# A change to a kernel

A Trainium2 kernel in raw Bass. Each change is traced through the code before it is run; then its result is given, and at the end why.

## The inputs

From the reference program:

~~~python
D_MODEL = 1024
BATCH = 1
SEQ = 512
DEPTH = 2
N_MIXERS = 2
HEAD_DIM = 64
N_Q_HEADS = D_MODEL // HEAD_DIM
N_KV_HEADS = N_Q_HEADS // 4
GROUP = N_Q_HEADS // N_KV_HEADS
ROT_DIM = HEAD_DIM // 4
ROPE_THETA = 500000.0
WINDOW = 128
BLOCK = 128
IDX_HEADS = 8
IDX_DIM = 64
IDX_ROT_DIM = IDX_DIM // 4
TOPK_MAX = 256
D_FF = 4 * D_MODEL
EPS = 1e-6
N_A = (DEPTH + 1) // 2
N_B = DEPTH // 2
QD = N_Q_HEADS * HEAD_DIM
KVD = N_KV_HEADS * HEAD_DIM
A_IN = QD + 2 * KVD
B_SPLITS = [QD, QD + KVD, QD + 2 * KVD, QD + 2 * KVD + IDX_HEADS * IDX_DIM,
            QD + 2 * KVD + IDX_HEADS * IDX_DIM + IDX_DIM]
B_IN = B_SPLITS[-1] + IDX_HEADS
kernel_name = "hybrid_swa_sink_dsa_trunk"
_drawn_inputs = setup_inputs
def setup_inputs(seed: int = 0) -> dict:
    key = jax.random.key(seed)
    ks = jax.random.split(key, 10)
    f32 = jnp.float32
    x = jax.random.normal(ks[0], (BATCH, SEQ, D_MODEL), f32)
    positions = jnp.broadcast_to(jnp.arange(SEQ, dtype=jnp.int32)[None, :], (BATCH, SEQ))
    norm_gains = 1.0 + 0.05 * jax.random.normal(ks[1], (DEPTH, 4, D_MODEL), f32)
    w_mlp_up = jax.random.normal(ks[2], (DEPTH, D_MODEL, D_FF), f32) * D_MODEL ** -0.5
    w_mlp_down = jax.random.normal(ks[3], (DEPTH, D_FF, D_MODEL), f32) * D_FF ** -0.5
    a_w_in = jax.random.normal(ks[4], (N_A, D_MODEL, A_IN), f32) * D_MODEL ** -0.5
    a_w_out = jax.random.normal(ks[5], (N_A, QD, D_MODEL), f32) * QD ** -0.5
    a_sinks = 0.5 * jax.random.normal(ks[6], (N_A, N_Q_HEADS), f32)
    b_w_in = jax.random.normal(ks[7], (N_B, D_MODEL, B_IN), f32) * D_MODEL ** -0.5
    b_w_out = jax.random.normal(ks[8], (N_B, QD, D_MODEL), f32) * QD ** -0.5
    return {"x": x, "positions": positions, "norm_gains": norm_gains,
            "w_mlp_up": w_mlp_up, "w_mlp_down": w_mlp_down,
            "a_w_in": a_w_in, "a_w_out": a_w_out, "a_sinks": a_sinks,
            "b_w_in": b_w_in, "b_w_out": b_w_out}
def setup_inputs(seed=0):
    import zlib
    import numpy as np
    out = dict(_drawn_inputs(seed))
    spreads = {}
    factors = {'a_sinks': 2.935}
    for name, (base, spread) in spreads.items():
        noise = np.random.default_rng([zlib.crc32(name.encode()), seed]).standard_normal(out[name].shape)
        drawn = base * np.exp(spread * noise) if base else spread * noise
        out[name] = __import__('jax').numpy.asarray(drawn.astype(out[name].dtype))
    for name, factor in factors.items():
        out[name] = (out[name] * factor).astype(out[name].dtype)
    return out
~~~

## The kernel

This version passes the check below. Parts that the changes do not touch are left out, as marked.

~~~python
import concourse.bass as bass
from concourse import mybir
from contextlib import ExitStack
P = 128
D, SEQ, DEPTH = 1024, 512, 2
NH, NKV, HD = 16, 4, 64
GROUP = NH // NKV
FF = 4 * D
IDX_HEADS, IDX_DIM = 8, 64
TOPK = min(256, SEQ // 4)
EPS = 1e-6
KT = D // P
NB = SEQ // P
# ... lines 14 to 19 left out
UNIT = 4 * 512
QUARTERS = 4
HID = FF // QUARTERS // P
UPS, PARTS, LAST = 4, 7, QUARTERS - 1
LAYER_TILES = 8 * QUARTERS + 8
KI_COLS = IDX_DIM + IDX_HEADS
# ... lines 26 to 30 left out
HALF = SEQ // 2
HALVES = (slice(0, HALF), slice(HALF, SEQ))
EVERY = slice(0, SEQ)
U = {"in0": 0, "out0": 6, "mlp0": 10, "qi": 51, "ki": 53, "in1": 54, "out1": 60, "mlp1": 64}
FIRSTS = {"in0": 0, "out0": 3, "mlp0": 5, "qi": 15, "ki": 16, "in1": 16, "out1": 19, "mlp1": 21}
PRODUCTS = (("A11", "B11"), ("S1", "T1"), ("S2", "T2"), ("S4", "B22"), ("A12", "B21"), ("S3", "T3"), ("A22", "T4"))
A_PLACE = (0, 1, 2, 3, 0, 1, 2)
# ... lines 38 to 46 left out
def down_unit(layer, n):
    return U[f"mlp{layer}"] + UPS + len(PHASE) * LAST + n
# ... lines 49 to 154 left out
def down_bank(layer, c, j):
    return ((j if c else j + 4) + 4 * layer) % 8
def blk(j):
    return slice(j * P, (j + 1) * P)
def hybrid_trunk(nc, x, positions, gains, w_up, w_down, a_in, a_out, sinks, b_in, b_out, consts, out):
# ... lines 160 to 162 left out
    with ctx:
# ... lines 164 to 174 left out
        def sem(name):
            return ctx.enter_context(nc.semaphore(name))
# ... lines 177 to 184 left out
        w_hi, w_lo = sb("w_hi", [2, UNIT], f32r), sb("w_lo", [2, UNIT], f32r)
# ... lines 186 to 189 left out
        s4 = at("s4", [4, HALF], f32, big + PARTS * 4096)
# ... lines 191 to 199 left out
        hid_a, hid_b = at("hid_a", [4, 2, HALF], f32, hid_at), at("hid_b", [4, 2, HALF], f32, hid_at + 8192)
        s3, tmp = at("s3", [4, HALF], f32, hid_at + 16384), at("tmp", [2, SEQ], f32, hid_at + 20480)
# ... lines 202 to 208 left out
        yg = sb("yg", [2, 512])
        waste = sb("waste", [D])
        G = sb("G", [D])
# ... lines 212 to 216 left out
        gT = sb("gT", [DEPTH * 4 * KT])
        rope_t, rope_u = at("rope_t", [8, ROT], f32, offset[0]), at("rope_u", [8, ROT], f32, offset[0] + 512)
        offset[0] += 1024
        small = sb("small", [192])
        top8 = sb("top8", [NB - 1, 8])
        wi = sb("wi", [NB, IDX_HEADS])
        g_rows = at("g_rows", [P], f32, yb_at)[0:DEPTH * 4 * KT, :]
        pos_i, pos_f = at("pos_i", [NB], i32, yb_at + 512), at("pos_f", [NB], f32, yb_at + 544)
        ang, turns, cos_arg = (at(name, [NB, HALF_ROT], f32, yb_at + 1024 + 128 * n) for n, name in enumerate(("ang", "turns", "cos_arg")))
        banks = [ctx.enter_context(nc.psum_tensor(f"bank{i}", [P, 512], f32)) for i in range(8)]
        own = band[:, P:2 * P]
        half_neg, eps4 = small[:, 0:4], small[:, 4:8]
        half_pi, ceiling = small[:, 8:9], small[:, 9:10]
        xs, xs_eps, rs_x = small[:, 12:16], small[:, 16:20], small[:, 20:24]
        msx, msx_sq, msx_eps = small[:, 24:28], small[:, 28:32], small[:, 32:36]
# ... lines 232 to 237 stand in the diff
                                                            sem("post_gain_in"))
        w_in = [sem(f"w_in{n}") for n in range(5)]
        w_hi_done, w_lo_done, first_half_done = sem("w_hi_done"), sem("w_lo_done"), sem("first_half_done")
        start_in, start_hi_done, start_lo_done = [sem(f"start_in{n}") for n in range(8)], sem("start_hi_done"), sem("start_lo_done")
        out_lo_done = sem("out_lo_done")
        gains_t, gains_out = sem("gains_t"), sem("gains_out")
        setup_v, setup_g, trig_v, trig = sem("setup_v"), sem("setup_g"), sem("trig_v"), sem("trig")
        h_t, h_hi, h_lo = sem("h_t"), sem("h_hi"), sem("h_lo")
        xs_done, xs_added, rs_x_done = sem("xs_done"), sem("xs_added"), sem("rs_x_done")
        d_done, kv_out, q_out, y_out = sem("d_done"), sem("kv_out"), sem("q_out"), sem("y_out")
        rope_v, k_roped, q_roped = sem("rope_v"), sem("k_roped"), sem("q_roped")
        k_t, k_hi_done, k_lo_done = sem("k_t"), sem("k_hi_done"), sem("k_lo_done")
        q_t, q_hi_done, q_lo_done = sem("q_t"), sem("q_hi_done"), sem("q_lo_done")
        ki_out, ki_tok_t, ki_tok_out, ki_roped, ki_twice_done = (sem("ki_out"), sem("ki_tok_t"), sem("ki_tok_out"),
                                                                 sem("ki_roped"), sem("ki_twice_done"))
        ki_t, ki_hi_done, ki_lo_done, wi_done = sem("ki_t"), sem("ki_hi_done"), sem("ki_lo_done"), sem("wi_done")
        idx_ready, idx_relu, idx_acc, top_v = sem("idx_ready"), sem("idx_relu"), sem("idx_acc"), sem("top_v")
        s_ready, s_masked, sink_put, exp_done = sem("s_ready"), sem("s_masked"), sem("sink_put"), sem("exp_done")
        inv_done, p_done = sem("inv_done"), sem("p_done")
        pt_ready, pt_out, pv_done = sem("pt_ready"), sem("pt_out"), sem("pv_done")
# ... lines 258 to 264 stand in the diff
        relu_done, half_used, hid_hi_done, hid_lo_done = sem("relu_done"), sem("half_used"), sem("hid_hi_done"), sem("hid_lo_done")
        s_made, t_made, s3_made, t3_made, acc_v = sem("s_made"), sem("t_made"), sem("s3_made"), sem("t3_made"), sem("acc_v")
        a_hi_done, a_lo_done, b_hi_done, b_lo_done = sem("a_hi_done"), sem("a_lo_done"), sem("b_hi_done"), sem("b_lo_done")
        out_in = sem("out_in")
        block = ctx.enter_context(nc.Block())
        def gain(layer, n, k):
            c = (layer * 4 + n) * KT + k
            return gT[:, c:c + 1]
        def in_reg(layer):
# ... lines 274 to 278 left out
        def w_place(u):
            name = stage_of(u)
            n = u - U[name]
            layer = 1 if u >= U["qi"] else 0
            if u == 2:
                return tuple(t[:, 4:8, :].rearrange("p k n -> p (k n)") for t in q_reg(0))
            if name[:3] == "out" and n >= 2:
                ks = slice(4 * n - 8, 4 * n - 4)
                return tuple(t[:, ks, :].rearrange("p k n -> p (k n)") for t in in_reg(layer))
            if name[:3] == "mlp" and n < 2:
                return tuple(t[:] for t in early[n])
            if name == "qi":
                return tuple(t[:] for t in early[1]) if n == 0 else (qi1_hi[:], qi1_lo[:])
            s = 1 if name == "ki" else u % 2
            return w_hi[:, s, :], w_lo[:, s, :]
        def half_no(u):
            layer = 1 if u >= U["qi"] else 0
            return (mlp_role(layer, u)[2] if stage_of(u)[:3] == "mlp" else u - U[stage_of(u)]) % 2
        def w_before(u):
# ... lines 298 to 301 left out
            if name == "qi":
                return U["mlp0"] + 1 if n == 0 else up_unit(0, LAST, 3)
            if name == "ki":
                return U["qi"] - 2
            if name == "in1" and n < 2:
                return U["ki"] if n else U["qi"] - 1
# ... lines 308 to 324 left out
                return tile_done, tile_no(layer, q + (what == "down"), 4 * (n // 2)) + 4
# ... lines 326 to 388 left out
        def hid_parts(layer, f):
            return tuple(hid_last[layer][f // 4][h][:, f % 4, :] for h in range(2))
        def a_of(name, a):
            ks = slice(2 * a, 2 * a + 2)
# ... lines 393 to 400 left out
        def y_of(j, c):
            return acc[:, ((0, 3) if j < 2 else (2, 1))[c], j % 2, :]
# ... lines 403 to 409 left out
        def q_place(t, layer, qn):
            c, j = divmod(qn if not layer else qn - 7, 4)
            ks = slice(4 * c, 4 * c + 4) if not layer else slice(4, 8) if c != 1 else slice(0, 4)
# ... lines 413 to 420 left out
        def _(sp):
# ... lines 422 to 444 left out
            def load_gain(norm):
# ... lines 446 to 450 left out
                sp.dma_start(G[:], v.broadcast_to([P, D])).then_inc(post_gain_in, 16)
# ... lines 452 to 537 left out
        def _(pool):
# ... lines 539 to 581 left out
            def normed(layer, n):
                N = 16 * layer + n
# ... lines 584 to 682 left out
        def _(act):
# ... lines 684 to 692 left out
            def split(u):
                whole = raw(RAW[u][0])
                name, n = stage_of(u), u - U[stage_of(u)]
                layer = 1 if u >= U["qi"] else 0
                w_h = w_place(u)[0]
                act.wait_ge(*loaded(u))
                if name[:3] == "mlp" and n < 2:
                    act.wait_ge(pt_ready, PT_AT[16 * (layer + 1)])
                elif u != 2:
                    act.wait_ge(*w_spent(w_before(u)))
                if name[:3] == "out" or name[:3] == "mlp" and mlp_role(layer, u)[0] == "down":
                    last = nc.scalar.activation(w_h, whole, ACT.Copy)
                elif name == "ki":
                    for k in range(KT):
                        cs = slice(k * KI_COLS, (k + 1) * KI_COLS)
                        last = nc.scalar.activation(w_h[:, cs], whole[:, cs], ACT.Copy, scale=gain(1, 0, k))
                else:
                    for k in range(4):
                        cs = slice(512 * k, 512 * k + 512)
                        last = nc.scalar.activation(w_h[:, cs], whole[:, cs], ACT.Copy,
                                                    scale=gain(layer, 2 if name[:3] == "mlp" else 0, 4 * half_no(u) + k))
                last.then_inc(w_hi_done, 1)
            def high(norm, j):
                layer = norm // 2
                for h in range(2):
                    act.wait_ge(h_t, h_no(norm, j, h) + 1)
                    bank = banks[t_bank(layer, ("h", norm, j, h))]
                    nc.scalar.activation(h_place(h_reg(norm)[0], j, h), bank[:].rearrange("p (k n) -> p k n", k=4),
                                         ACT.Copy).then_inc(h_hi, 1)
            squares = {"x": 0, "y": 0}
            waste_free = []
            def x_square(norm, j):
# ... lines 725 to 736 left out
                nc.scalar.activation(waste[:], X[:, j, :], ACT.Square, scale=1.0 / 32,
                                     accum_out=xs[:, j:j + 1]).then_inc(xs_done, 1)
            def y_square(norm, j, c):
                if waste_free:
                    act.wait_ge(*waste_free[-1])
                squares["y"] += 1
                waste_free.append((sq_done, squares["y"]))
                if norm % 2:
                    d = d_no(norm // 2, "out", c, j)
                    act.wait_ge(d_done, d + 1)
                    v = banks[d_bank(norm // 2, d)][:]
                else:
                    act.wait_ge(tile_out, LAYER_TILES * (norm // 2) - 8 + 4 * c + j + 1)
                    v = y_of(j, c)
                nc.scalar.activation(waste[:, 0:512], v, ACT.Square, scale=1.0 / 32, accum_out=sq[:, j, c:c + 1]).then_inc(sq_done, 1)
# ... lines 752 to 756 left out
            def q_scaled(layer, c, j):
# ... lines 758 to 766 left out
                else:
                    nc.scalar.activation(v.rearrange("p (r a c) -> p a r c", r=4, a=2), bank[:].rearrange("p (a r c) -> p a r c", a=2, r=4),
                                         ACT.Copy, scale=rs_x[:, j:j + 1]).then_inc(q_out, 1)
# ... lines 770 to 777 left out
            def relued(X_):
# ... lines 779 to 782 left out
                nc.scalar.activation(relu[:, X_ % 2, 0:W], banks[idx_bank(X_)][:, 0:W], ACT.Relu).then_inc(idx_relu, 1)
            def expo(layer, n, c):
                N = 16 * layer + n
# ... lines 786 to 791 left out
                nc.scalar.activation(v, v, ACT.Exp, bias=neg_max[:, N % 3, c:c + 1], scale=-1.0,
                                     accum_out=row_sum[:, N % 3, c:c + 1]).then_inc(exp_done, 1)
            def pt_copy(layer, K):
# ... lines 795 to 797 left out
                nc.scalar.activation(pt[:, K % PT_PLACES, :], banks[t_bank(layer, ("pt", K))][:], ACT.Copy).then_inc(pt_out, 1)
# ... lines 799 to 847 left out
            def relu_tile(layer, q, t):
                act.wait_ge(tile_done, tile_no(layer, q, t) + 1)
                if t >= 2 or q:
                    act.wait_ge(tile_out, tile_no(layer, q, t - 2) + 1)
                nc.scalar.activation(tmp[:, t % 2, :], banks[hid_bank(layer, q, t)][:], ACT.Relu).then_inc(relu_done, 1)
            def a_high(layer, q, i, a):
# ... lines 854 to 856 left out
                else:
                    act.wait_ge(tile_out, tile_no(layer, q, a if i == 0 and q == 0 else 2 * a + 1 if i == 0 else 7) + 1)
# ... lines 859 to 863 left out
            def b_high(layer, q, i, a):
# ... lines 865 to 871 left out
                nc.scalar.activation(half_of(w_hi[:, u % 2, :], a), b_of(name, a), ACT.Copy).then_inc(b_hi_done, 1)
            def up_split(layer, q, n, ks):
                u = up_unit(layer, q, n)
                act.wait_ge(*loaded(u))
                for k in ks:
                    cs = slice(512 * k, 512 * k + 512)
                    act.wait_ge(*row_free(u, k))
                    nc.scalar.activation(w_hi[:, u % 2, cs], raw(4)[:, cs], ACT.Copy,
                                         scale=gain(layer, 2, 4 * (n % 2) + k)).then_inc(up_hi_done, 1)
            def hid_high(layer, f):
                act.wait_ge(tile_out, tile_no(layer, LAST, f) + 1)
                for i in (4, 3) if f < 4 else (5, 6):
                    act.wait_ge(*part_used(layer, LAST - 1, i, 1))
                nc.scalar.activation(hid_parts(layer, f)[0], hid_tile(f), ACT.Copy).then_inc(hid_hi_done, 1)
            def mlp(layer):
# ... lines 887 to 941 left out
                for n in range(1, 4):
                    split(down_unit(layer, n))
                if not layer:
                    act.wait_ge(acc_v, PARTS)
                    split(U["qi"])
                for j in range(NB):
                    y_square(norm, j, 0)
            high(0, 0)
            act.wait_ge(gains_out, 1)
            start_split(0, (0, 1))
            high(0, 1)
# ... lines 953 to 957 left out
            nc.scalar.activation(sin_t[:, :, 0:HALF_ROT], ang[:], ACT.Sin, scale=-1.0).then_inc(trig, 1)
# ... lines 959 to 962 left out
            nc.scalar.activation(cos_t[:, :, 0:HALF_ROT], cos_arg[:], ACT.Sin, bias=half_pi, scale=-1.0).then_inc(trig, 1)
            nc.scalar.activation(cos_t[:, :, HALF_ROT:ROT], cos_arg[:], ACT.Sin, bias=half_pi, scale=-1.0).then_inc(trig, 1)
            kv_scaled(0, 0)
            high(0, 2)
            kv_scaled(0, 1)
            x_square(0, 2)
            high(0, 3)
# ... lines 970 to 978 left out
            q_scaled(0, 1, 1)
            k_high(0, 3)
            attention(0)
            split(10)
            y_square(1, 3, 0)
            split(11)
            y_square(1, 3, 1)
            high(1, 2)
            high(1, 3)
# ... lines 988 to 1001 stand in the diff
            split(U["ki"])
            x_square(2, 3)
            q_scaled(1, 0, 1)
            high(2, 3)
            q_high(1, 8)
            q_scaled(1, 0, 2)
            split(54)
            q_high(1, 9)
            act.wait_ge(d_done, d_no(1, "ki", 0, 0) + 1)
            nc.scalar.activation(ki_raw[0:KI_COLS, :], banks[d_bank(1, d_no(1, "ki", 0, 0))][0:KI_COLS, :], ACT.Copy).then_inc(ki_out, 1)
# ... lines 1012 to 1014 left out
            nc.scalar.activation(ki_hi[:], banks[t_bank(1, ("ki_back",))][:], ACT.Copy).then_inc(ki_hi_done, 1)
# ... lines 1016 to 1051 left out
            q_scaled(1, 2, 1)
            act.wait_ge(idx_acc, 24)
            attention(1)
            split(64)
            y_square(3, 3, 0)
            split(65)
            y_square(3, 3, 1)
            high(3, 2)
            high(3, 3)
# ... lines 1061 to 1068 stand in the diff
                for k in ks:
                    cs = slice(512 * k, 512 * k + 512)
# ... lines 1071 to 1077 stand in the diff
                w_h, w_l = w_place(u)
                dve.wait_ge(w_hi_done, hi_no(u))
                if name[:3] == "out" or name[:3] == "mlp" and mlp_role(layer, u)[0] == "down":
                    last = nc.vector.tensor_tensor(w_l, whole, w_h.bitcast(f32), ALU.subtract)
                elif name == "ki":
                    for k in range(KT):
                        cs = slice(k * KI_COLS, (k + 1) * KI_COLS)
# ... lines 1085 to 1096 stand in the diff
                    dve.wait_ge(h_hi, h_no(norm, j, h) + 1)
                    hi, lo = h_reg(norm)
                    bank = banks[t_bank(layer, ("h", norm, j, h))]
                    nc.vector.tensor_tensor(h_place(lo, j, h), bank[:].rearrange("p (k n) -> p k n", k=4),
                                            h_place(hi, j, h).bitcast(f32), ALU.subtract).then_inc(h_lo, 1)
            def k_low(layer, j):
                dve.wait_ge(k_hi_done, 4 * layer + j + 1)
                nc.vector.tensor_tensor(k_lo[:, :, blk(j)], banks[t_bank(layer, ("k", 4 * layer + j))][:, 0:256].rearrange(
                    "p (a n) -> p a n", a=2), k_hi[:, :, blk(j)].bitcast(f32), ALU.subtract).then_inc(k_lo_done, 1)
            def q_low(layer, qn):
                dve.wait_ge(q_hi_done, qn + 1)
                hi, lo = q_reg(layer)
                nc.vector.tensor_tensor(q_place(lo, layer, qn), banks[t_bank(layer, ("q", qn))][:].rearrange("p (r n) -> p r n", r=4),
                                        q_place(hi, layer, qn).bitcast(f32), ALU.subtract).then_inc(q_lo_done, 1)
            def out_gained(layer, j, c):
                norm = 2 * layer + 1
                dve.wait_ge(sq_done, 8 * (norm - 1) + 2 * j + c + 1)
                dve.wait_ge(post_gain_in, 16 * norm)
                if j >= 2:
                    dve.wait_ge(x_new, 8 * (norm - 1) + 2 * (j - 2) + c + 1)
# ... lines 1117 to 1126 stand in the diff
                if norm % 2 == 0:
                    dve.wait_ge(msx_v, 3 * (norm // 2))
                if norm > 1:
                    dve.wait_ge(rs_y_done, 4 * (norm - 2) + j + 1)
                nc.vector.scalar_tensor_tensor(out=sq_sum[:, js], in0=sq[:, j, 1:2], scalar=sq[:, j, 0:1], in1=(eps4 if norm % 2 else msx_eps)[:, js],
                                               op0=ALU.add, op1=ALU.add).then_inc(ms_done, 1)
            def x_update(norm, j):
                n = 4 * (norm - 1) + j
                dve.wait_ge(rs_y_done, n + 1)
                if norm % 2:
                    dve.wait_ge(y_out, 8 * (norm // 2) + 2 * j + 2)
                    parts = (yb[:, j % 2, 0:512], yb[:, j % 2, 512:1024])
# ... lines 1139 to 1145 stand in the diff
                    nc.vector.scalar_tensor_tensor(out=xv, in0=v, scalar=rs_y[:, j:j + 1], in1=xv, op0=ALU.mult,
                                                   op1=ALU.add).then_inc(x_new, 1)
            def masked(layer, n, es):
                N = 16 * layer + n
                p, i, rh = turn(layer, n)
                W = width(layer, i)
                mask = own if i == 0 else score[:, i - 1, 0:W] if layer else band[:]
                if es[0] == 0 and (n >= 3 or layer):
                    dve.wait_ge(pt_ready, PT_AT[N - 2])
                for e in es:
# ... lines 1156 to 1159 left out
                    src = banks[s_bank(layer, a)][:, 256 * rr:256 * rr + W] if W <= 256 else banks[s_bank(layer, a)][:, 0:W]
                    nc.vector.tensor_tensor_reduce(out=probs[:, N % 3, c, 0:W], in0=src, in1=mask, scale=-SCALE,
                                                   scalar=ceiling if layer else neg_sink[:, h:h + 1],
                                                   op0=ALU.add, op1=ALU.min, accum_out=neg_max[:, N % 3, c:c + 1]).then_inc(s_masked, 1)
            def inverse(layer, n):
                N = 16 * layer + n
                dve.wait_ge(exp_done, 4 * N + 4)
                nc.vector.reciprocal(inv_sum[:, N % 3, :], row_sum[:, N % 3, :]).then_inc(inv_done, 1)
            def o_low(layer, pair):
                p, i = PAIRS[layer][pair]
                hi, lo = (t[:, 4 * p:4 * p + 4, blk(i)] for t in q_reg(layer))
                dve.wait_ge(o_hi_done, 8 * layer + pair + 1)
                nc.vector.tensor_tensor(lo, banks[o_bank(layer, pair)][:].rearrange("p (r n) -> p r n", r=4),
                                        hi.bitcast(f32), ALU.subtract).then_inc(o_lo_done, 1)
            def attention(layer, others):
                norm = 2 * layer + 1
                pending = []
                for n in range(-1, 17):
# ... lines 1178 to 1189 left out
                    for j in H_TURN[layer].get(n, ()):
                        low(norm, j)
# ... lines 1192 to 1246 left out
            def top_mask(b):
                v = score[:, b - 1, 0:(b + 1) * P]
                nc.vector.tensor_scalar(v, v, TAKEN / 2, NEG, ALU.is_gt, ALU.mult).then_inc(top_v, 1)
                top_n[0] += 1
                top_wait()
            def accumulate(X_):
# ... lines 1253 to 1260 left out
                if h == 0:
                    nc.vector.tensor_scalar(v, relu[:, X_ % 2, 0:W], wi[:, b, h:h + 1], None, ALU.mult).then_inc(idx_acc, 1)
                else:
                    nc.vector.scalar_tensor_tensor(out=v, in0=relu[:, X_ % 2, 0:W], scalar=wi[:, b, h:h + 1], in1=v,
                                                   op0=ALU.mult, op1=ALU.add).then_inc(idx_acc, 1)
            def causal(b):
                dve.wait_ge(idx_acc, 8 * b)
                v = score[:, b - 1, b * P:(b + 1) * P]
                nc.vector.tensor_tensor(v, v, own, ALU.add).then_inc(top_v, 1)
                top_n[0] += 1
                top_wait()
            def squared(layer, q, t):
# ... lines 1273 to 1277 left out
                if q == 0 and t < 4:
                    m = 2 * (t % 2)
                    nc.vector.tensor_tensor(hid_a[:, m:m + 2, t // 2, :], tmp[:, t % 2, :].rearrange("p (a n) -> p a n", a=2),
                                            bank[:].rearrange("p (a n) -> p a n", a=2), ALU.mult).then_inc(tile_out, 1)
                else:
                    nc.vector.tensor_tensor(hid_tile(t), tmp[:, t % 2, :], bank[:], ALU.mult).then_inc(tile_out, 1)
            def a_low(layer, q, i, a):
                hi, lo = (v[:, 2 * a:2 * a + 2, :] for v in hid[layer][A_PLACE[i]])
                dve.wait_ge(a_hi_done, part_no(layer, q, i, a))
                nc.vector.tensor_tensor(lo, a_of(PRODUCTS[i][0], a), hi.bitcast(f32), ALU.subtract).then_inc(a_lo_done, 1)
            def b_low(layer, q, i, a):
                u = part_unit(layer, q, i)
                dve.wait_ge(b_hi_done, part_no(layer, q, i, a))
                nc.vector.tensor_tensor(half_of(w_lo[:, u % 2, :], a), b_of(PRODUCTS[i][1], a),
                                        half_of(w_hi[:, u % 2, :], a).bitcast(f32), ALU.subtract).then_inc(b_lo_done, 1)
            def hidden_sum(layer, q, name, a):
                if name == "S1":
                    dve.wait_ge(tile_out, tile_no(layer, q, 4 + 2 * a + 1) + 1)
# ... lines 1296 to 1323 left out
            def s3_sum(layer, q):
                for a in range(2):
                    dve.wait_ge(tile_out, tile_no(layer, q, 2 * a + 1 if q else 2 + a) + 1)
# ... lines 1327 to 1338 left out
            def taken(layer, q, i):
                for j in range(2):
# ... lines 1341 to 1345 left out
                    else:
                        dve.wait_ge(part_out, part_tile(layer, q - 1, i, j) + 1)
                        nc.vector.tensor_tensor(v, v, bank, ALU.add).then_inc(part_out, 1)
# ... lines 1349 to 1363 left out
            def hid_low(layer, f):
                hi, lo = hid_parts(layer, f)
                dve.wait_ge(hid_hi_done, 8 * layer + f + 1)
                nc.vector.tensor_tensor(lo, hid_tile(f), hi.bitcast(f32), ALU.subtract).then_inc(hid_lo_done, 1)
            def down(layer, c, j):
                v = y_of(j, c)
                dve.wait_ge(tile_done, tile_no(layer, QUARTERS, 4 * c + j) + 1)
                dve.wait_ge(acc_v, PARTS * layer + PARTS)
                nc.vector.tensor_tensor(v, v, banks[down_bank(layer, c, j)][:], ALU.add).then_inc(tile_out, 1)
            def mlp(layer):
# ... lines 1374 to 1390 left out
                for q in range(LAST):
# ... lines 1392 to 1450 left out
                    else:
                        split(down_unit(layer, 0))
                    taken(layer, q, 5)
                for f in range(4, 8):
                    hid_low(layer, f)
                taken(layer, LAST - 1, 6)
                split(down_unit(layer, 1))
                totals(layer)
                split(down_unit(layer, 2))
                for j in range(NB):
                    down(layer, 0, j)
                split(down_unit(layer, 3))
# ... lines 1463 to 1486 stand in the diff
                    low(2, 2)
                    x_update(2, 3)
                    split(U["ki"])
                    low(2, 3)
            nc.vector.memset(half_pi, PI / 2).then_inc(setup_v, 1)
            nc.vector.memset(ceiling, -NEG).then_inc(setup_v, 1)
            dve.wait_ge(gains_t, 1)
            nc.vector.tensor_copy(gT[:], banks[7][:, 0:DEPTH * 4 * KT]).then_inc(gains_out, 1)
            low(0, 0)
            dve.wait_ge(gains_out, 1)
            start_split(0, (0, 1))
            low(0, 1)
# ... lines 1499 to 1508 left out
            for j in range(NB):
                link(nc.vector.tensor_scalar(ang[:, j, :], inv_freq, pos_f[:, j:j + 1], None, ALU.mult))
            link(nc.vector.tensor_scalar(turns[:], ang[:], 1.0 / (2 * PI), ROUND, ALU.mult, ALU.add))
            link(nc.vector.tensor_scalar(turns[:], turns[:], -ROUND, None, ALU.add))
            for c in TWO_PI_PARTS:
                link(nc.vector.scalar_tensor_tensor(out=ang[:], in0=turns[:], scalar=-c, in1=ang[:], op0=ALU.mult, op1=ALU.add))
# ... lines 1515 to 1517 left out
            nc.vector.tensor_scalar(neg_sink, sink, -1.0, None, ALU.mult).then_inc(setup_v, 1)
            low(0, 2)
            low(0, 3)
# ... lines 1521 to 1537 left out
            nc.vector.tensor_tensor(ki_tok[:], banks[t_bank(1, ("ki_tok",))][:, 0:NB * KI_COLS].rearrange("p (j c) -> p j c", j=NB),
                                    rs_x.unsqueeze(2).broadcast_to([P, NB, KI_COLS]), ALU.mult).then_inc(ki_tok_out, 1)
            dve.wait_ge(ki_tok_out, 1)
            nc.vector.tensor_scalar(wi[:], ki_tok[:, :, IDX_DIM:KI_COLS], IDX_SCALE, None, ALU.mult).then_inc(wi_done, 1)
# ... lines 1542 to 1546 left out
            nc.vector.tensor_tensor(ki_lo[:], banks[t_bank(1, ("ki_back",))][:], ki_hi[:].bitcast(f32), ALU.subtract).then_inc(ki_lo_done, 1)
# ... lines 1548 to 1605 left out
        def _(pe):
# ... lines 1607 to 1627 left out
            def d_free(layer, d):
# ... lines 1629 to 1636 left out
                if layer:
                    if old < 20:
                        pe.wait_ge(tile_out, LAYER_TILES - 4)
# ... lines 1640 to 1654 left out
            def dense(u, h, layer, d, xs_, j, ks=(0, 1, 2, 3)):
                hi, lo = halves(w_place(u))
                bank = banks[d_bank(layer, d)] if h or ks[0] else d_free(layer, d)
                for k in ks:
                    xh, xl = xs_[0][:, 4 * h + k, blk(j)], xs_[1][:, 4 * h + k, blk(j)]
# ... lines 1660 to 1663 left out
            def start_work():
                for u, order in ((0, ((0, 0), (0, 1), (1, 0), (1, 1), (0, 2), (1, 2), (0, 3), (1, 3))),
                                 (1, tuple((j, k) for j in range(2) for k in range(4)))):
                    hi, lo = halves(w_place(u))
                    xs_ = in_reg(0)
                    for n, (j, k) in enumerate(order):
# ... lines 1670 to 1675 left out
                        xh, xl = xs_[0][:, 4 * u + k, blk(j)], xs_[1][:, 4 * u + k, blk(j)]
# ... lines 1677 to 1705 left out
            def ki_work():
                u, d = U["ki"], d_no(1, "ki", 0, 0)
                hi, lo = (t[:, 0:KT * KI_COLS].rearrange("p (k n) -> p k n", k=KT) for t in w_place(u))
# ... lines 1709 to 1711 left out
                xh, xl = in_reg(1)
# ... lines 1713 to 1770 left out
            def index(first):
                b = first // 8 + 1
                W = (b + 1) * P
                if first == 0:
                    pe.wait_ge(tile_out, LAYER_TILES)
# ... lines 1776 to 1789 left out
            def scores(layer, n, rr):
                N = 16 * layer + n
# ... lines 1792 to 1810 left out
            def transposes(layer, n, c):
                N = 16 * layer + n
# ... lines 1813 to 1819 left out
            def weighted(layer, n, c):
                N = 16 * layer + n
# ... lines 1822 to 1891 left out
            def mlp(layer):
# ... lines 1893 to 1895 left out
                def up_half(h, half):
                    u = u0 + h
                    hi, lo = halves(w_place(u))
                    cols = HALVES[half]
                    if half == 0:
                        pe.wait_ge(*low_of(u))
                    pe.wait_ge(h_lo, h_no(norm, 2 * half + 1, h) + 1)
                    for n, (k, m) in enumerate((k, m) for k in range(4) for m in range(4)):
# ... lines 1904 to 1911 left out
                        if h == 1 and k == 3 and m % 2 == 1:
                            ins.then_inc(tile_done, 1)
                def up(q, n):
                    g, h = n // 2, n % 2
                    u = up_unit(layer, q, n)
                    hi, lo = (t[:, u % 2, :].rearrange("p (k n) -> p k n", k=4) for t in (w_hi, w_lo))
# ... lines 1918 to 1920 left out
                    for k, m in order:
# ... lines 1922 to 1924 left out
                        if h == 0 and k == 0:
# ... lines 1926 to 1930 left out
                            else:
                                pe.wait_ge(tile_out, (tile_no(layer, 0, m) if (q, g) == (1, 0) else tile_no(layer, q, t - 4)) + 1)
                        ins = three(banks[hid_bank(layer, q, t)][:], hi[:, k, blk(m)], lo[:, k, blk(m)], xs_[0][:, 4 * h + k, :],
                                    xs_[1][:, 4 * h + k, :], h == 0 and k == 0, h == 1 and k == 3)
                        if h == 1 and k == 3:
                            ins.then_inc(tile_done, 1)
# ... lines 1937 to 1940 left out
                def product(q, i):
                    u = part_unit(layer, q, i)
                    hi, lo = (v[:, u % 2, :].rearrange("p (k n) -> p k n", k=4) for v in (w_hi, w_lo))
                    xh, xl = hid[layer][A_PLACE[i]]
                    for k in range(4):
# ... lines 1946 to 1948 left out
                        for j in range(2):
                            bank = banks[part_bank(layer, q, i, j)]
                            if k == 0:
                                if q == 0 and i < 2:
                                    pe.wait_ge(tile_out, tile_no(layer, 0, 4 + 2 * i + j) + 1)
                                else:
                                    pe.wait_ge(part_out, part_tile(layer, q, i - 2, j) + 1)
                            nc.tensor.matmul(bank[:], xh[:, k, blk(j)], hi[:, k, :], start=k == 0, stop=False)
                            nc.tensor.matmul(bank[:], xh[:, k, blk(j)], lo[:, k, :], start=False, stop=False)
                            ins = nc.tensor.matmul(bank[:], xl[:, k, blk(j)], hi[:, k, :], start=False, stop=k == 3)
# ... lines 1959 to 1962 left out
                def down(c, h, j, ks=(0, 1, 2, 3)):
                    u = down_unit(layer, 2 * c + h)
                    hi, lo = (v[:, u % 2, :].rearrange("p (k n) -> p k n", k=4) for v in (w_hi, w_lo))
                    bank = banks[down_bank(layer, c, j)]
                    if j == 0:
                        pe.wait_ge(*low_of(u))
                    if h == 0:
                        if c == 0:
                            pe.wait_ge(tile_out, tile_no(layer, LAST, 4 + j) + 1)
                        else:
                            pe.wait_ge(part_out, part_tile(layer, LAST - 1, 6 if j < 2 else 5, j % 2) + 1)
                    for k in ks:
                        f = 4 * h + k
                        if c == 0 and j == 0:
                            pe.wait_ge(hid_lo_done, 8 * layer + f + 1)
                        xh, xl = (v[:, blk(j)] for v in hid_parts(layer, f))
                        nc.tensor.matmul(bank[:], xh, hi[:, k, :], start=h == 0 and k == 0, stop=False)
                        nc.tensor.matmul(bank[:], xh, lo[:, k, :], start=False, stop=False)
                        ins = nc.tensor.matmul(bank[:], xl, hi[:, k, :], start=False, stop=h == 1 and k == 3)
                    if ks[-1] < 3:
                        return
                    if h == 1:
# ... lines 1985 to 1990 stand in the diff
                up_half(1, 1)
                up(0, 2)
                up(0, 3)
                for q in range(LAST):
                    for what, n in PHASE:
                        if what == "up":
                            up(q + 1, n)
                        else:
                            product(q, n)
# ... lines 2000 to 2011 stand in the diff
            pe.wait_ge(const_in, 16)
            new_x(0, 0)
            pe.wait_ge(gains_in, 16)
            nc.tensor.transpose(banks[7][:, 0:DEPTH * 4 * KT], g_rows, ident[0:DEPTH * 4 * KT, 0:DEPTH * 4 * KT]).then_inc(gains_t, 1)
            new_x(0, 1)
            start_work()
            in_work(0, 4)
            new_x(0, 3)
            for s in (6, 5, 7, 8, 9, 10, 11):
# ... lines 2021 to 2083 left out
def kernel(x, positions, norm_gains, w_mlp_up, w_mlp_down, a_w_in, a_w_out, a_sinks, b_w_in, b_w_out):
# ... lines 2085 to 2095 left out
    ):
        a = np.ascontiguousarray(a).reshape(shape)
        arrays[f"in_{name}"] = a
        args.append(nc.dram_tensor(f"in_{name}", a.shape, mybir.dt.from_np(a.dtype), kind="ExternalInput").ap())
# ... lines 2100 to 2103 left out
~~~

## The check

Each version is built for the chip and then run in the instruction-level simulator with its race detector on. The run must end, and the outputs must be finite and agree with the reference within bounds. A version can fail by a data race, a semaphore race, a deadlock, NaN or inf, wrong values, a read of memory that it has not written, or a refusal by the build. The simulator fills memory that was never written with NaN and refuses most reads of bytes that still belong to an earlier tile. The race detector takes semaphore waits and drains, with what follows from them, as order. Queue order serves between TensorE's matmuls and transposes, except in the row-tile case below; on another engine it does not order a compute instruction's write after an earlier compute instruction's read, whatever the distance. It also counts as data races, when nothing orders them, two engines on one PSUM bank and 32-partition quadrant, reads included; two matmuls from different row tiles of one tiling mode into one bank and quadrant; and two Pool instructions in which different Q7 cores both read or both write the same 16 partitions, the cores being counted from each operand's start partition. A wait on an engine's compute instruction covers its earlier compute instructions. Most reads of SBUF or PSUM bytes last written under another tensor's name are refused, padding included.

## Change 1, to the kernel above

~~~diff
--- before.py
+++ after.py
@@ -232,6 +232,7 @@
         sq = small[:, 36:44].rearrange("p (j c) -> p j c", j=NB)
         sq_sum, rs_y = small[:, 44:48], small[:, 52:56]
         sink, neg_sink = small[:, 64:80], small[:, 80:96]
+        sq_last = small[:, 144:147]
         neg_max, row_sum, inv_sum = (small[:, c:c + 12].rearrange("p (s r) -> p s r", s=3) for c in (96, 112, 128))
         x_in = [sem(f"x_in{j}") for j in range(NB)]
         const_in, pos_in, sink_in, gains_in, post_gain_in = (sem("const_in"), sem("pos_in"), sem("sink_in"), sem("gains_in"),
@@ -258,7 +259,7 @@
         o_hi_done, o_lo_done = sem("o_hi_done"), sem("o_lo_done")
         sq_done, yg_done, yg_last_done, ms_done, rs_y_done, x_new = (sem("sq_done"), sem("yg_done"), sem("yg_last_done"), sem("ms_done"),
                                                                  sem("rs_y_done"), sem("x_new"))
-        msx_v = sem("msx_v")
+        msx_v, sq_last_v = sem("msx_v"), sem("sq_last_v")
         tile_done, tile_out = sem("tile_done"), sem("tile_out")
         up_hi_done, up_lo_done, up_used = sem("up_hi_done"), sem("up_lo_done"), sem("up_used")
         part_done, part_out = sem("part_done"), sem("part_out")
@@ -988,14 +989,14 @@
             split(12)
             split(13)
             mlp(0)
+            y_square(2, 0, 1)
             split(U["qi"] + 1)
-            y_square(2, 0, 1)
             y_square(2, 1, 1)
+            high(2, 0)
             x_square(2, 0)
-            high(2, 0)
+            high(2, 1)
             y_square(2, 2, 1)
             x_square(2, 1)
-            high(2, 1)
             y_square(2, 3, 1)
             high(2, 2)
             x_square(2, 2)
@@ -1061,8 +1062,15 @@
             split(66)
             split(67)
             mlp(1)
-            for j in range(NB):
+            for j in range(NB - 1):
                 y_square(4, j, 1)
+            for h, cols in enumerate(HALVES):
+                act.wait_ge(*waste_free[-1])
+                act.wait_ge(tile_out, 2 * LAYER_TILES + h)
+                squares["y"] += 1
+                waste_free.append((sq_done, squares["y"]))
+                nc.scalar.activation(waste[:, 0:HALF], y_of(3, 1)[:, cols], ACT.Square, scale=1.0 / 32,
+                                     accum_out=sq_last[:, h:h + 1]).then_inc(sq_done, 1)
         @block.vector
         def _(dve):
             def start_split(u, ks):
@@ -1071,7 +1079,7 @@
                     dve.wait_ge(start_hi_done, 4 * u + k + 1)
                     nc.vector.scalar_tensor_tensor(out=w_lo[:, u, cs], in0=w_raw[:, u, cs], scalar=gain(0, 0, 4 * u + k),
                                                    in1=w_hi[:, u, cs].bitcast(f32), op0=ALU.mult, op1=ALU.subtract).then_inc(start_lo_done, 1)
-            def split(u):
+            def split(u, ks=(0, 1, 2, 3)):
                 whole = raw(RAW[u][0])
                 name, n = stage_of(u), u - U[stage_of(u)]
                 layer = 1 if u >= U["qi"] else 0
@@ -1085,12 +1093,13 @@
                         last = nc.vector.scalar_tensor_tensor(out=w_l[:, cs], in0=whole[:, cs], scalar=gain(1, 0, k),
                                                               in1=w_h[:, cs].bitcast(f32), op0=ALU.mult, op1=ALU.subtract)
                 else:
-                    for k in range(4):
+                    for k in ks:
                         cs = slice(512 * k, 512 * k + 512)
                         g = gain(layer, 2 if name[:3] == "mlp" else 0, 4 * half_no(u) + k)
                         last = nc.vector.scalar_tensor_tensor(out=w_l[:, cs], in0=whole[:, cs], scalar=g,
                                                               in1=w_h[:, cs].bitcast(f32), op0=ALU.mult, op1=ALU.subtract)
-                last.then_inc(w_lo_done, 1)
+                if ks[-1] == 3:
+                    last.then_inc(w_lo_done, 1)
             def low(norm, j):
                 layer = norm // 2
                 for h in range(2):
@@ -1117,10 +1126,21 @@
                 cs = slice(512 * c, 512 * c + 512)
                 nc.vector.tensor_tensor(yb[:, j % 2, cs], banks[d_bank(layer, d_no(layer, "out", c, j))][:], G[:, cs],
                                         ALU.mult).then_inc(y_out, 1)
-            def last_gained():
-                dve.wait_ge(tile_out, 2 * LAYER_TILES)
+            def last_down(h):
+                v, cols = y_of(3, 1)[:, HALVES[h]], HALVES[h]
+                dve.wait_ge(tile_done, 2 * LAYER_TILES + h)
+                nc.vector.tensor_tensor(v, v, banks[down_bank(1, 1, 3)][:, cols], ALU.add).then_inc(tile_out, 1)
+                dve.wait_ge(tile_out, 2 * LAYER_TILES + h)
                 dve.wait_ge(x_new, 28)
-                nc.vector.tensor_tensor(yg[:, 1, :], y_of(3, 1), G[:, 512:1024], ALU.mult).then_inc(yg_last_done, 1)
+                nc.vector.tensor_tensor(yg[:, 1, cols], v, G[:, 512 + HALF * h:512 + HALF * h + HALF], ALU.mult).then_inc(yg_last_done, 1)
+            def last_mean_square():
+                dve.wait_ge(sq_done, 8 * DEPTH * 2)
+                dve.wait_ge(rs_y_done, 12)
+                nc.vector.scalar_tensor_tensor(out=sq_last[:, 2:3], in0=sq_last[:, 0:1], scalar=sq[:, 3, 0:1], in1=msx_eps[:, 3:4],
+                                               op0=ALU.add, op1=ALU.add).then_inc(sq_last_v, 1)
+                dve.wait_ge(sq_last_v, 1)
+                dve.wait_ge(sq_done, 8 * DEPTH * 2 + 1)
+                nc.vector.tensor_tensor(sq_sum[:, 3:4], sq_last[:, 2:3], sq_last[:, 1:2], ALU.add).then_inc(ms_done, 1)
             def mean_square(norm, j):
                 js = slice(j, j + 1)
                 dve.wait_ge(sq_done, 8 * (norm - 1) + (2 * j + 2 if norm % 2 else 4 + j + 1))
@@ -1139,7 +1159,7 @@
                 else:
                     dve.wait_ge(yg_done, 4 * norm - 4 + (j + 1 if (norm, j) != (4, 3) else 0))
                     if (norm, j) == (4, 3):
-                        dve.wait_ge(yg_last_done, 1)
+                        dve.wait_ge(yg_last_done, 2)
                     parts = (y_of(j, 0), yg[:, j % 2, :])
                 for c, v in enumerate(parts):
                     xv = X[:, j, 512 * c:512 * c + 512]
@@ -1463,24 +1483,28 @@
                 if not layer:
                     split(U["qi"])
                 if layer:
-                    for j in range(NB):
+                    for j in range(NB - 1):
                         down(1, 1, j)
-                        if j == 3:
-                            last_gained()
                         mean_square(norm, j)
                         x_update(norm, j)
+                    for h in range(2):
+                        last_down(h)
+                    last_mean_square()
+                    x_update(norm, 3)
                 else:
                     down(0, 1, 0)
-                    split(U["qi"] + 1)
                     mean_square(2, 0)
+                    x_update(2, 0)
                     down(0, 1, 1)
-                    x_update(2, 0)
+                    split(U["qi"] + 1, (0,))
                     mean_square(2, 1)
+                    split(U["qi"] + 1, (1,))
                     x_update(2, 1)
+                    low(2, 0)
                     down(0, 1, 2)
-                    low(2, 0)
+                    low(2, 1)
                     mean_square(2, 2)
-                    low(2, 1)
+                    split(U["qi"] + 1, (2, 3))
                     x_update(2, 2)
                     down(0, 1, 3)
                     mean_square(2, 3)
@@ -1985,6 +2009,16 @@
                         ins.then_inc(tile_done, 1)
                     elif j == 3:
                         ins.then_inc(first_half_done, 1)
+                def last_down():
+                    hi, lo = (v[:, down_unit(1, 3) % 2, :].rearrange("p (k n) -> p k n", k=4) for v in (w_hi, w_lo))
+                    bank = banks[down_bank(1, 1, 3)]
+                    for half, cols in enumerate(HALVES):
+                        for k in range(4):
+                            xh, xl = (v[:, blk(3)] for v in hid_parts(1, 4 + k))
+                            nc.tensor.matmul(bank[:, cols], xh, hi[:, k, cols], start=False, stop=False)
+                            nc.tensor.matmul(bank[:, cols], xh, lo[:, k, cols], start=False, stop=False)
+                            ins = nc.tensor.matmul(bank[:, cols], xl, hi[:, k, cols], start=False, stop=half == 1 and k == 3)
+                        ins.then_inc(tile_done, 1)
                 up_half(0, 0)
                 up_half(1, 0)
                 up_half(0, 1)
@@ -2000,12 +2034,16 @@
                 for h in range(2):
                     for j in range(NB):
                         down(0, h, j)
-                for h, j in ((0, 0), (0, 1), (0, 2), (1, 0), (1, 1), (0, 3), (1, 2)):
+                for h, j in ((0, 0), (0, 1), (0, 2), (1, 0), (1, 1)):
                     down(1, h, j)
                 if layer:
-                    down(1, 1, 3)
+                    down(1, 1, 2)
+                    down(1, 0, 3)
+                    last_down()
                 else:
+                    down(1, 0, 3)
                     new_x(2, 0)
+                    down(1, 1, 2)
                     down(1, 1, 3, (0, 1))
                     new_x(2, 1)
                     down(1, 1, 3, (2, 3))
~~~

### Trace

1. The diff, hunk by hunk.
- `sq_last = small[:, 144:147]`: three new columns of `small`.
- Semaphore `sq_last_v` is added.
- ScalarE, layer 0 tail: `y_square(2, 0, 1)` now comes before `split(U["qi"] + 1)`; `high(2, 0)` and `high(2, 1)` move earlier.
- ScalarE end: `y_square(4, 3, 1)` becomes two half squares, with `accum_out` in `sq_last[:, 0:1]` and `[:, 1:2]`, waiting on `tile_out` 80 and 81.
- VectorE `split` takes `ks` and increments `w_lo_done` only when `ks[-1] == 3`.
- VectorE `last_gained` becomes `last_down(h)`, two half adds and two half gains; `last_mean_square` is new.
- `x_update` (4, 3) waits for `yg_last_done` 2.
- VectorE layer 1 tail and layer 0 tail are reordered.
- TensorE `last_down` is new: bank `down_bank(1, 1, 3)` in two column halves, each incrementing `tile_done`.
- TensorE order: layer 1 runs (1,2), (0,3), `last_down`; layer 0 runs (0,3), `new_x(2, 0)`, (1,2), then (1,3) in pieces.

2. Do columns 144:147 overlap another view of `small`? The printed views end with `inv_sum` at 128:140, and `small` has 192 columns. Nothing printed claims 144 onward. Columns 0 and 1 are written by the two `accum_out` and column 2 by VectorE, each ahead of its read if the counts hold; step 3 takes the counts.

3. `sq_done` counts. Each norm gives 8 increments, so norms 1 to 4 once gave 32. Now `y_square(4, 2, 1)` brings 31, the half squares 32 and 33. `last_mean_square` waits for `8 * DEPTH * 2` = 32 before reading `sq_last[:, 0:1]` and `sq[:, 3, 0:1]`, and for 33 before `sq_last[:, 1:2]`. Column 2 is read after `sq_last_v` 1. These agree. The write of `waste[:, 0:HALF]` is ordered behind the previous square by `act.wait_ge(*waste_free[-1])`. The `sq_sum` overwrite waits for `rs_y_done` 12, which is `4 * (4 - 2) + 3 + 1`, the same number as in `mean_square(4, 3)`.

4. `tile_out` and `tile_done` at the end. LAYER_TILES = 8*4+8 = 40, so two layers end at 80. The wait in `y_square(4, j, 1)` is 80 - 8 + 4 + j + 1: 77, 78, 79 for j = 0, 1, 2. VectorE `last_down(0)` brings 80 and `last_down(1)` 81, matching `2 * LAYER_TILES + h` on ScalarE. On TensorE the h = 1 calls of c = 1 bring `tile_done` to 77, 78, 79, then `last_down` gives 80 and 81. VectorE waits for 80 with h = 0 and 81 with h = 1. No count deadlocks here.

5. `yg[:, 1, cols]` is written after `x_new` 28. x_new after (norm 4, j = 1) is 24 + 4 = 28, the update that read slot 1. The two gains raise `yg_last_done` to 2, which `x_update(4, 3)` awaits. That read is covered.

6. Layer 0 `split(U["qi"] + 1, ...)`: calls with (0,), (1,), (2, 3) write w_l columns 0:512, 512:1024, 1024:2048. Only the third increments `w_lo_done`. A reader that needs the unit waits for that increment, and a wait on an engine's compute instruction covers its earlier compute instructions. Each call repeats `dve.wait_ge(w_hi_done, hi_no(u))`, which is harmless. Other splits use the default and increment once.

7. Could the layer 0 order deadlock? VectorE does `down(0, 1, 0)`, mean square, `x_update(2, 0)`. That needs `sq_done` 13, from `y_square(2, 0, 1)`, which ScalarE now issues first, needing `tile_out` 37 from `down(0, 1, 0)`. No cycle. VectorE then meets `low(2, 0)` ahead of `down(0, 1, 2)`. It needs `high(2, 0)`, which needs `new_x(2, 0)` on TensorE, now ahead of `down(1, 1, 2)`. The body of `new_x` and its bank-free waits are left out, so whether it asks for the `tile_out` of j = 2 cannot be read. The c = 0 down banks are (j+4)%8 = 4 to 7, already drained by `down(0, 0, j)`, so free banks exist. ScalarE's `high(2, 1)` before `y_square(2, 2, 1)` needs `new_x(2, 1)`, whose preceding `down(1, 1, 2)` and `down(1, 1, 3, (0, 1))` have h = 1 and j nonzero, hence no VectorE wait. The printed lines show no cycle.

8. TensorE `last_down` operands. `down(1, 0, 3)` starts the bank with `start=h == 0 and k == 0` over all 512 columns. The halves then accumulate with `start=False`, so the written bits stand. `pe.wait_ge(*low_of(u))` for this unit ran in `down(1, 1, 0)`, and `hid_lo_done` was awaited for every f in c = 0, j = 0. The data reads are ordered and the sums would come out right.

9. Which engines hold the last bank, and when? `down_bank(1, 1, 3)` = (3 + 4) % 8 = 7. TensorE, half 0: 12 matmuls into `bank[:, 0:256]`, the last with `ins.then_inc(tile_done, 1)`, value 80. Half 1 follows at once: 12 matmuls into `bank[:, 256:512]`, no wait in front, value 81 at the end. VectorE `last_down(0)`: `dve.wait_ge(tile_done, 2 * LAYER_TILES + h)` = 80, then `tensor_tensor(v, v, banks[down_bank(1, 1, 3)][:, cols], ALU.add)` reads columns 0:256 of bank 7 on all 128 partitions.

10. Is that read ordered with the half 1 writes? The wait for 80 covers half 0 only. `last_down` on TensorE waits for nothing from VectorE between halves, and VectorE waits for 81 only with h = 1, after this read. The columns are disjoint, but [P, 512] float32 is 2 KiB per partition, one bank. The Trainium skill, "PSUM — Partial Sum Buffer", says that a TensorE write and a VectorE read on one bank and quadrant collide even at disjoint columns. The check counts exactly that as a data race. All four quadrants are shared, and no schedule supplies an edge.

11. Does a second pair exist? The h = 1 read waits for 81, after every matmul, so it is clean. ScalarE reads `y_of(3, 1)` from `acc` in SBUF; half 0's square and VectorE's half 1 add touch different columns. The fault stays with the first read.

12. Weighing: the counts and `small` columns hold. The layer 0 reorder leaves a small unread risk in `new_x`. The unordered use of bank 7 by half 1 matmuls and VectorE's half 0 read is certain from printed lines and needs no particular timing. The forecast is a data race, reported as a PSUM bank conflict at the tail of layer 1.

Verdict before the run: it fails with a data race (chance of passing: 4 in 100).

### Result

The version failed with a data race.

~~~text
PsumBankConflict: PSUM bank conflict (core 0): DVE READ(bank7) and the earlier PE WRITE(bank7) both use PSUM bank 7, partitions 0-31, and nothing orders them: the earlier instruction is PE instruction #5281 and engine DVE is only synchronized with PE instructions through #5269.
Prior Instruction I-11949 :  PE Matmult out=[dt.float32@bank7_set+256:[[512, 128], [1, 256]]] in=[dt.float32r@w_hi_79_set+1792:[[4096, 128], [1, 256]], dt.float32r@hid_last1_1_lo_77_set+1920:[[2048, 128], [1, 128]]] start_tensor_calc=False stop_tensor_calc=True tile_size=(128, 128) tile_position=(0, 0)  update:S[tile_done]++1
Current Instruction I-5674 : DVE TensorTensor wait:S[tile_done]>=80 out=[dt.float32@acc_84_set+1536:[[7168, 128], [1, 256]]] in=[dt.float32@acc_84_set+1536:[[7168, 128], [1, 256]], dt.float32@bank7_set:[[512, 128], [1, 256]]] op=AluOpType.add  update:S[tile_out]++1
~~~

## Trying a fix

Steps 9 and 10 found this. Half 0 ends at PE #5269, which the DVE wait `tile_done` >= 80 covers; #5281, twelve matmuls later, ends half 1 at bank7 offset 256. The halves need separate banks, from `down(1, 0, 3)` onward.

~~~diff
--- before.py
+++ after.py
@@ -1130,5 +1130,6 @@
                 v, cols = y_of(3, 1)[:, HALVES[h]], HALVES[h]
                 dve.wait_ge(tile_done, 2 * LAYER_TILES + h)
-                nc.vector.tensor_tensor(v, v, banks[down_bank(1, 1, 3)][:, cols], ALU.add).then_inc(tile_out, 1)
+                bank = banks[down_bank(1, 0, 0) if h else down_bank(1, 1, 3)]
+                nc.vector.tensor_tensor(v, v, bank[:, cols], ALU.add).then_inc(tile_out, 1)
                 dve.wait_ge(tile_out, 2 * LAYER_TILES + h)
                 dve.wait_ge(x_new, 28)
@@ -2011,13 +2012,19 @@
                         ins.then_inc(first_half_done, 1)
                 def last_down():
-                    hi, lo = (v[:, down_unit(1, 3) % 2, :].rearrange("p (k n) -> p k n", k=4) for v in (w_hi, w_lo))
-                    bank = banks[down_bank(1, 1, 3)]
-                    for half, cols in enumerate(HALVES):
-                        for k in range(4):
-                            xh, xl = (v[:, blk(3)] for v in hid_parts(1, 4 + k))
-                            nc.tensor.matmul(bank[:, cols], xh, hi[:, k, cols], start=False, stop=False)
-                            nc.tensor.matmul(bank[:, cols], xh, lo[:, k, cols], start=False, stop=False)
-                            ins = nc.tensor.matmul(bank[:, cols], xl, hi[:, k, cols], start=False, stop=half == 1 and k == 3)
-                        ins.then_inc(tile_done, 1)
+                    pe.wait_ge(part_out, part_tile(1, LAST - 1, 5, 1) + 1)
+                    pe.wait_ge(tile_out, tile_no(1, QUARTERS, 0) + 1)
+                    for h in range(2):
+                        hi, lo = (v[:, down_unit(1, 2 + h) % 2, :].rearrange("p (k n) -> p k n", k=4) for v in (w_hi, w_lo))
+                        for half, cols in enumerate(HALVES):
+                            bank = banks[down_bank(1, 0, 0) if half else down_bank(1, 1, 3)]
+                            for k in range(4):
+                                xh, xl = (v[:, blk(3)] for v in hid_parts(1, 4 * h + k))
+                                nc.tensor.matmul(bank[:, cols], xh, hi[:, k, cols], start=h == 0 and k == 0, stop=False)
+                                nc.tensor.matmul(bank[:, cols], xh, lo[:, k, cols], start=False, stop=False)
+                                ins = nc.tensor.matmul(bank[:, cols], xl, hi[:, k, cols], start=False, stop=h == 1 and k == 3)
+                            if h == 1:
+                                ins.then_inc(tile_done, 1)
+                        if h == 0:
+                            ins.then_inc(first_half_done, 1)
                 up_half(0, 0)
                 up_half(1, 0)
@@ -2039,5 +2046,4 @@
                 if layer:
                     down(1, 1, 2)
-                    down(1, 0, 3)
                     last_down()
                 else:
~~~

Half 0 stays in bank 7 and half 1 sums all eight hidden tiles in bank 0, which VectorE drained at `tile_out` 73, now awaited. The `tile_done` counts 80 and 81 and the one `first_half_done` increment remain. Each bank has its own `start`. New risks are an unprinted later user of bank 0 or of unit 2's weights, and a fault in the reordered layer 0 or the final mean square that this one hid. Passing is likelier. Chance of passing: 82 in 100.

The patched version passed the check.

The run confirms that no race is left in the simulator and that the sums agree; the patched version was not run on a chip. The patch cures the fault and keeps the two-half drain. As to order alone, the cause's "The halves need separate banks" is too strong: holding half 1 back until VectorE had read half 0 would also order them, at the price of that overlap, though with the change's flags half 0 would then be read before the group's `stop`. The new wait for `tile_out` 73 was not tested alone.

## Why change 1 failed

The rule, stated by the check and by the Trainium skill's page "PSUM — Partial Sum Buffer", is that two engines may not use one bank and 32-partition quadrant unordered, whatever the columns. Before the change, `down(1, 1, 3)` incremented `tile_done` only after its last matmul, so the VectorE read waited for every write to the bank.

A chip is exposed too: the PSUM page reports `PSUM_COLLISION` and wrong read data for such overlap at disjoint columns. This kernel was not run on one.

The trace in hindsight. Steps 9 and 10 decided it. Step 7 rested on the left-out body of `new_x`; the patched version keeps the layer 0 reorder and the partial `split` calls, so its simulator pass settles that doubt for the check. It also keeps `sq_last` and the two half squares, so the counts of steps 2 to 5 ran as traced. The accumulation that step 8 followed in one bank now runs in two, each with its own `start`.

To carry over. When a PSUM accumulation is split into column halves with an increment after each, so that another engine can drain the first half early, check whether the second half still writes the same bank and quadrant and, if it does, whether a wait orders those writes against the drain; disjoint columns do not separate the engines.
